# Eight-head gated linear recurrence and differential attention block with gated merge

A Trainium2 kernel in raw Bass, and a series of changes to it. Each change is traced through the code, then its result is given.

The kernel projects 528 tokens through weight sections split into a high part and a low residual, runs a gated recurrence branch and a differential attention branch for each of eight heads, and then merges and projects the result. The sync engine loads weight units into four slots, the scalar engine makes the high part and empties much of PSUM, the vector engine makes the residual and does the masks, rotation, maxima and normalisation, and the tensor engine walks 64 steps per head that mix projections with branch work. Heads 0 to 6 run in a loop on the scalar, vector and tensor engines and head 7 is written out after it. Counting semaphores order everything: `hg_done` rises 13 times and `at_done` 14 times per head, while `lo_ready`, `w_used` and `sec_taken` pace the weight units. The vector engine orders its own dependent instructions with `dve_own`, padded to 48 per head.

## The inputs

The reference program's inputs, by name, type and shape:

~~~text
x: float32 [1, 512, 1024]
meta_tokens: float32 [16, 1024]
norm_g: float32 [1, 1024]
w_in: float32 [1, 1024, 10240]
hg_lb_logits: float32 [2, 1024]
hg_norm_g: float32 [1, 128]
da_lambda: float32 [1, 4, 64]
da_norm_g: float32 [1, 128]
w_branch_a: float32 [1, 1024, 1024]
w_branch_b: float32 [1, 1024, 1024]
w_out: float32 [1, 1024, 1024]
final_g: float32 [1024]
~~~

## The kernel

This version passes the check below. Parts that the changes do not touch are left out, as marked.

~~~python
import numpy as np
import concourse.bass as bass
from concourse import mybir
F32 = mybir.dt.float32
F32R = mybir.dt.float32r
BF16 = mybir.dt.bfloat16
U32 = mybir.dt.uint32
ALU = mybir.AluOpType
ACT = mybir.ActivationFunctionType
AX = mybir.AxisListType
P = 128
D = 1024
SEQ = 512
META = 16
TOK = META + SEQ
KT = D // P
HEADS = D // P
CH = SEQ // P
NT = CH + 1
EPS = 1e-6
LAM_INIT = 0.2
DA_D = 64
SCALE = DA_D ** -0.5
ROPE_DIM = DA_D // 4
ROPE_THETA = 500000.0
NEG = -1e30
LEVELS = [1 << i for i in range(7)]
MASKED = 6
HQ, HF, HI, HZ, AQ, AK, AV, AZ, GA, GB = (i * D for i in range(10))
UNIT = 1024
SLOTS = 4
SECTIONS = 8
COLS = (HF, HQ, AK, AQ, HI, HZ, AV, AZ)
AHEAD = 4
T0 = SECTIONS * HEADS
T_UNITS = 4 * KT
O0 = T0 + T_UNITS
ALL_UNITS = O0 + 8
HG_STEPS = ["diag", "l1", "l2", "l4", "l8", "l16", "l32", "l64", "keys", "values", "sums", "out", "turn"]
AT_STEPS = ["s0", "s1", "values", "t0", "s2", "a0", "t1", "a1", "t2", "s3", "a2", "t3", "a3", "turn"]
HG, AT = len(HG_STEPS), len(AT_STEPS)
def constants():
    ident = np.eye(P, dtype=np.float32)
    q, k = np.arange(P)[:, None], np.arange(P)[None, :]
    bias = np.where(k <= q, np.float32(0), np.float32(NEG)).astype(np.float32)
    masks = np.zeros((P, MASKED, P // 2), np.uint32)
    s = np.arange(P)[:, None]
    j = np.arange(P // 2)[None, :]
    for i, m in enumerate(LEVELS[:MASKED]):
        t = (j // m) * 2 * m + m + j % m
        masks[:, i, :] = (s // (2 * m) == t // (2 * m)) & (s % (2 * m) < m)
    half = ROPE_DIM // 2
    inv = np.float32(ROPE_THETA) ** (-np.arange(half, dtype=np.float32) * np.float32(2.0) / np.float32(ROPE_DIM))
    ang = np.arange(TOK, dtype=np.float32)[None, :] * inv.astype(np.float32)[:, None]
    cos, sin = np.cos(ang), np.sin(ang)
    rope = np.zeros((P, 2, TOK), np.float32)
    rope[:, 0, :] = 1.0
    for c in (0, DA_D):
        rope[c:c + half, 0], rope[c + half:c + ROPE_DIM, 0] = cos, cos
        rope[c:c + half, 1], rope[c + half:c + ROPE_DIM, 1] = -sin, sin
    return {"c_ident": ident, "c_bias": bias, "c_masks": masks, "c_rope": rope}
def build(nc, x, meta_tokens, norm_g, w_in, lb_logits, hg_norm_g, da_lambda, da_norm_g,
          w_branch_a, w_branch_b, w_out, final_g, c_ident, c_bias, c_masks, c_rope, out):
# ... lines 64 to 68 left out
    w_out = w_out.rearrange("l (k p) n -> p (l k) n", p=P)
    def at(name, shape, dt, offset):
        size = int(np.prod(shape[1:])) * (2 if dt == BF16 else 4)
        return nc.alloc_sbuf_tensor_at(name, shape, dt, offset=offset), offset + (size + 31) // 32 * 32
    base = 16512
    uT_hi, o = at("uT_hi", [P, KT, TOK], F32R, base)
# ... lines 75 to 133 left out
    def cols(n):
        taken[0] += n
        return small[:, taken[0] - n:taken[0]]
# ... lines 137 to 141 left out
    ps = nc.alloc_psum_tensor("ps", [P, 8, 512], F32)
    def bank(i):
        return ps[:, i, :]
    B_HG, B_S, B_T, B_A = 3, 4, 6, 7
    PAIR = ps[:, 0:2, 0:TOK // 2]
# ... lines 147 to 172 left out
    def convert_hi(act, u, slot, loads):
        act.wait_ge(w_loaded[slot], 16 * loads)
        if not isinstance(u, int) or u >= SLOTS:
            act.wait_ge(w_used, u - SLOTS + 1)
        act.activation(w_hi[:, slot, :], w_raw[:, slot, :], ACT.Copy).then_inc(hi_ready, 1)
    def convert_lo(eng, u, slot):
        eng.wait_ge(hi_ready, u + 1)
        eng.tensor_tensor(w_lo[:, slot, :], w_raw[:, slot, :], w_hi[:, slot, :].bitcast(F32),
                          ALU.subtract).then_inc(lo_ready, 1)
    def hg(h, step):
        return HG * (h + 1) + HG_STEPS.index(step) + 1
    def atn(h, step):
        return AT * (h + 1) + AT_STEPS.index(step) + 1
    def n_keys(b):
        return META + (b + 1) * P
    block = nc.Block()
    with block:
        @block.sync
        def _(sp):
            def load(u, slot, src):
                if not isinstance(u, int):
                    sp.wait_ge(lo_ready, u - SLOTS + 1)
                    sp.sem_inc(slot_free, 1)
                elif u >= SLOTS:
                    sp.wait_ge(lo_ready, u - SLOTS + 1)
                sp.dma_start(w_raw[:, slot, :].rearrange("p (k n) -> p k n", k=src.shape[1]), src) \
                    .then_inc(w_loaded[slot], 16)
            def section(h, s, u, slot):
                load(u, slot, w_in[:, :, bass.ds(h * P + COLS[s], P)])
# ... lines 202 to 253 left out
        def _(pe):
            def three(dst, w, rhs, start, stop):
                pe.matmul(dst, w[0], rhs[0], start=start, stop=False, skip_group_check=True)
                pe.matmul(dst, w[0], rhs[1], start=False, stop=False, skip_group_check=True)
                return pe.matmul(dst, w[1], rhs[0], start=False, stop=stop, skip_group_check=True)
# ... lines 259 to 277 left out
            def groups(n, s, slot, ks):
                if ks[0] == 0:
                    pe.wait_ge(lo_ready, n + 1)
                    if not isinstance(n, int) or n >= 2:
                        pe.wait_ge(sec_taken, n - 1)
                for k in ks:
                    w = tuple(a[:, slot, k * P:(k + 1) * P] for a in (w_hi, w_lo))
                    if s % 2 == 0:
                        for b in range(2):
                            rhs = tuple(a[:, k, b * (TOK // 2):(b + 1) * (TOK // 2)] for a in (uT_hi, uT_lo))
                            last = three(PAIR[:, b, :], w, rhs, k == 0, k == KT - 1)
                    else:
                        rhs = tuple(a[:, k, META:TOK] for a in (uT_hi, uT_lo))
                        last = three(bank(2), w, rhs, k == 0, k == KT - 1)
                    if k == KT - 1:
                        last.then_inc(w_used, 1)
            def merge_gate(i, ks):
                n = T0 + i
                if ks[0] == 0:
                    pe.wait_ge(lo_ready, n + 1)
                    pe.wait_ge(sec_taken, n - 1)
                for k in ks:
                    w = tuple(a[:, i, k * P:(k + 1) * P] for a in (w_hi, w_lo))
                    rhs = tuple(a[:, k, META:TOK] for a in (uT_hi, uT_lo))
                    last = three(bank(0 if i % 2 == 0 else 2), w, rhs, k == 0, k == KT - 1)
                if ks[-1] == KT - 1:
                    last.then_inc(w_used, 1)
            for s in range(AHEAD):
                groups(s, s, s, range(KT))
            def level(h, e):
                dst = bank(B_HG)
                if e == 0:
                    pe.wait_ge(k_ready, h + 1)
                    pe.wait_ge(og_ready, 2 * h + 1)
                else:
                    if e >= 2:
                        pe.wait_ge(lvl_ready, 7 * h + e - 1)
                    pe.wait_ge(lvl_taken, 8 * h + e)
                if e == 7:
                    pe.wait_ge(sec_taken, SECTIONS * h + 5)
                    pe.transpose(dst[0:META, 256:256 + P], vT_a[:, 0:META], ident[:, :])
                for c in range(CH):
                    kc = kk[:, META + c * P:META + (c + 1) * P]
                    qc = qq[:, c * P:(c + 1) * P]
                    if e == 0:
                        mm = pe.matmul(dst[:, c * P:(c + 1) * P], kc, q_raw[:, c * P:(c + 1) * P],
                                       start=True, stop=True)
                    elif e <= MASKED:
                        m = LEVELS[e - 1]
                        second = qc.rearrange("p (b two m) -> p b two m", two=2, m=m)[:, :, 1, :]
                        mm = pe.matmul(dst[:, c * 64:(c + 1) * 64].rearrange("p (b m) -> p b m", m=m),
                                       kc, second, start=True, stop=True)
                    else:
                        mm = pe.matmul(dst[0:64, c * 64:(c + 1) * 64], kc[:, 0:64], qc[:, 64:128],
                                       start=True, stop=True)
                mm.then_inc(hg_done, 1)
            def keys_token_major(h):
                pe.wait_ge(lvl_ready, 7 * h + 7)
                pe.wait_ge(lvl_taken, 8 * h + 8)
                for c in range(CH - 1):
                    pe.transpose(bank(B_HG)[:, c * P:(c + 1) * P],
                                 kk[:, META + c * P:META + (c + 1) * P], ident[:, :])
                pe.transpose(bank(B_HG)[0:META, (CH - 1) * P:], kk[:, 0:META], ident[:, :]).then_inc(hg_done, 1)
            def values_token_major(vT, b, done):
                for c in range(CH):
                    mm = pe.transpose(bank(b)[:, c * P:(c + 1) * P],
                                      vT[:, META + c * P:META + (c + 1) * P], ident[:, :])
                mm.then_inc(done, 1)
            def state_sums(h):
                pe.wait_ge(va_ready, h + 1)
                g = bank(B_HG)
                for c in range(CH - 1):
                    pe.matmul(g[:, (c + 1) * P:(c + 2) * P], k_tok[:, c, :], v_a[:, c, :], start=True, stop=True)
                pe.matmul(g[:, 0:P], k_tok[0:META, CH - 1, :], v_a[0:META, CH, :], start=True, stop=True) \
                    .then_inc(hg_done, 1)
            def outputs(h):
                pe.wait_ge(st_ready, h + 1)
                for c in range(CH):
                    dst = bank(B_HG)[:, c * P:(c + 1) * P]
                    pe.matmul(dst, aa[:, c, :], v_a[:, c, :], start=True, stop=False)
                    mm = pe.matmul(dst, qq[:, c * P:(c + 1) * P], st[:, c, :], start=False, stop=True)
                mm.then_inc(hg_done, 1)
            def turn(h, branch, b, done):
                pe.wait_ge(on_ready, 2 * h + 1 + branch)
                for c in range(CH):
                    mm = pe.transpose(bank(b)[:, c * P:(c + 1) * P], on[:, c, :], ident[:, :])
                mm.then_inc(done, 1)
            def scores(h, b):
                if b == 0:
                    pe.wait_ge(rope_ready, h + 1)
                else:
                    pe.wait_ge(exp_done, 8 * h + 2 * b)
                if b == CH - 1:
                    pe.wait_ge(pT_ready, 4 * h + b)
                for comp in range(2):
                    rows = slice(comp * DA_D, (comp + 1) * DA_D)
                    q = qT[rows, b * P:(b + 1) * P]
                    n = n_keys(b)
                    if b < CH - 1:
                        at_k, dst = 0, bank(B_S + comp)[:, 0:n]
                    else:
                        at_k, dst = META, bank(B_S + comp)
                        if comp == 1:
                            pe.wait_ge(meta_scored, 2 * h + 1)
                        pe.matmul(bank(B_T)[:, comp * META:(comp + 1) * META], q, kT[rows, 0:META],
                                  start=True, stop=True).then_inc(meta_scored, 1)
                    w = n - P - at_k
                    pe.matmul(dst[:, 0:w], q, kT[rows, at_k:n - P], start=True, stop=True)
                    pe.matmul(dst[:, w:w + P], q, kT[rows, n - P:n], start=True, stop=False)
                    mm = pe.matmul(dst[:, w:w + P], ident_bf[:, :], bias_bf[:, :], start=False, stop=True)
                mm.then_inc(at_done, 1)
            def turn_probs(h, b):
                pe.wait_ge(p_ready, 4 * h + b + 1)
                p = e1[:, b % 2, :]
                if b == 0:
                    pe.wait_ge(vb_ready, h + 1)
                    pe.transpose(bank(B_T)[0:META, 256:256 + P], vT_b[:, 0:META], ident[:, :])
                else:
                    pe.wait_ge(pT_ready, 4 * h + b)
                for j in range(b + 1):
                    pe.transpose(bank(B_T)[:, j * P:(j + 1) * P], p[:, META + j * P:META + (j + 1) * P],
                                 ident[:, :])
                dst = bank(B_T if b < CH - 1 else B_A)[0:META, 3 * P:]
                pe.transpose(dst, p[:, 0:META], ident[:, :]).then_inc(at_done, 1)
            def attend(h, b):
                pe.wait_ge(pT_ready, 4 * h + b + 1)
                dst = bank(B_A)[:, b * P:(b + 1) * P]
                for j in range(b + 1):
                    pe.matmul(dst, pT[:, j, :], v_b[:, j, :], start=(j == 0), stop=False)
                pe.matmul(dst, pT[0:META, CH, :], v_b[0:META, CH, :], start=False, stop=True) \
                    .then_inc(at_done, 1)
            def head(h, last):
                for t in range(SECTIONS * KT):
                    p, g = t // KT, t % KT
                    if p < SECTIONS - AHEAD or not last:
                        groups(SECTIONS * h + AHEAD + p, (p + AHEAD) % SECTIONS, p % SLOTS, [g])
                    else:
                        merge_gate(p - 4, [g])
                    if t in (3, 6, 9, 12, 15, 18, 21, 24):
                        level(h, t // 3 - 1)
                    if t == 20:
                        scores(h, 0)
                    if t == 25:
                        scores(h, 1)
                    if t == 26:
                        keys_token_major(h)
                    if t == 27:
                        pe.wait_ge(sec_taken, SECTIONS * h + 7)
                        pe.wait_ge(og_ready, 2 * h + 2)
                        values_token_major(vT_b, B_T, at_done)
                    if t == 28:
                        pe.wait_ge(ktok_ready, h + 1)
                        values_token_major(vT_a, B_HG, hg_done)
                    if t == 29:
                        turn_probs(h, 0)
                    if t == 30:
                        scores(h, 2)
                    if t == 31:
                        state_sums(h)
                    if t == 32:
                        attend(h, 0)
                    if t == 34:
                        outputs(h)
                    if t == 35:
                        turn_probs(h, 1)
                    if t == 37:
                        attend(h, 1)
                    if t == 39:
                        turn(h, 0, B_HG, hg_done)
                    if t == 40:
                        turn_probs(h, 2)
                    if t == 42:
                        scores(h, 3)
                    if t == 43:
                        attend(h, 2)
                    if t == 49:
                        turn_probs(h, 3)
                    if t == 52:
                        attend(h, 3)
                    if t == 58:
                        turn(h, 1, B_T, at_done)
            with pe.Fori(0, HEADS - 1) as h:
                head(h, False)
            head(HEADS - 1, True)
            def product(u, slot, rhs, dst):
                pe.wait_ge(lo_ready, u + 1)
                for k in range(KT):
                    w = tuple(a[:, slot, k * P:(k + 1) * P] for a in (w_hi, w_lo))
                    last = three(dst, w, tuple(a[:, k, :] for a in rhs), k == 0, k == KT - 1)
                last.then_inc(w_used, 1)
            u_x = tuple(a[:, :, META:TOK] for a in (uT_hi, uT_lo))
            branches = (oa_hi, oa_lo), (ob_hi, ob_lo)
            pe.wait_ge(sec_taken, T0 + 4)
            pe.wait_ge(oglo_ready, 2 * HEADS)
            for d in range(2):
# ... lines 473 to 484 left out
            for j in range(2):
                for c in range(4):
                    pe.wait_ge(lo_ready, O0 + 4 * j + c + 1)
                    if j == 1 and c == 0:
                        pe.wait_ge(y_taken, 2 * KT)
                    if j == 0:
                        pe.wait_ge(mlo_ready, 2 * c + 2)
                    for t in range(CH):
                        for k in range(2):
                            mt = tuple(a[:, 2 * c + k, t * P:(t + 1) * P] for a in (m_hi, m_lo))
                            ws = tuple(a[:, c, 512 * k:512 * (k + 1)] for a in (w_hi, w_lo))
                            last = three(bank(4 * j + t), mt, ws, c == 0 and k == 0, c == 3 and k == 1)
                        if c == 3 and t < CH - 1:
                            last.then_inc(o_done, 1)
                    last.then_inc(w_used, 1)
        @block.scalar
        def _(act):
# ... lines 502 to 512 left out
            act.dma_start(masks[:, :, :], c_masks).then_inc(tables_in, 16)
            act.dma_start(rope[:, :, :], c_rope).then_inc(tables_in, 16)
            act.sem_inc(og_ready, 2)
            act.sem_inc(hg_done, HG)
# ... lines 517 to 520 left out
            def square_x(i):
                m = P if i < CH else META
                act.wait_ge(*((x_loaded[i], 16) if i < CH else (meta_in, 16)))
                if i > 0:
                    act.wait_ge(x_squared, i)
                act.activation(x_sq[0:m, :], x_in[0:m, i, :], ACT.Square, accum_out=ss[0:m, i:i + 1]) \
                    .then_inc(x_squared, 1)
            def turned_x(i):
                act.wait_ge(x_turned, i + 1)
                if i == CH:
                    act.activation(uT_hi[:, :, 0:META], bank(0)[:, 0:KT * META].rearrange("p (k t) -> p k t", k=KT),
                                   ACT.Copy).then_inc(u_ready_hi, 1)
                    return
                for g in range(2):
                    ins = act.activation(uT_hi[:, 4 * g:4 * g + 4, META + i * P:META + (i + 1) * P],
                                         bank(2 * i + g).rearrange("p (k t) -> p k t", k=4), ACT.Copy)
                ins.then_inc(u_ready_hi, 1)
# ... lines 538 to 555 left out
            def take(h, s):
                act.wait_ge(w_used, SECTIONS * h + s + 1)
                first = isinstance(h, int) and h == 0
                pair = lambda t: t.rearrange("p (b t) -> p b t", b=2)
                if s == 0:
                    act.wait_ge(hg_done, hg(h - 1, "keys"))
                    act.activation(pair(kk[:, :]), PAIR, ACT.Tanh, scale=0.5).then_inc(sec_taken, 1)
                elif s == 1:
                    act.wait_ge(hg_done, hg(h - 1, "diag"))
                    act.activation(q_raw[:, :], bank(2), ACT.Copy).then_inc(sec_taken, 1)
                elif s == 2:
                    act.wait_ge(at_done, atn(h - 1, "s3"))
                    act.activation(pair(kT[:, :]), PAIR, ACT.Copy).then_inc(sec_taken, 1)
                elif s == 3:
                    act.wait_ge(at_done, atn(h - 1, "s3"))
                    act.activation(qT[:, :], bank(2), ACT.Copy).then_inc(sec_taken, 1)
                elif s == 4:
                    act.wait_ge(hg_done, hg(h - 1, "values"))
                    act.activation(pair(vT_a[:, :]), PAIR, ACT.Copy).then_inc(sec_taken, 1)
                elif s == 6:
                    act.wait_ge(at_done, atn(h - 1, "t0"))
                    act.activation(pair(vT_b[:, :]), PAIR, ACT.Copy).then_inc(sec_taken, 1)
                else:
                    act.wait_ge(gate_ready, 2 * h + (2 if s == 5 else 3))
                    act.activation(th_z[:, :], bank(2), ACT.Tanh, scale=0.5)
                    act.activation(z_g[:, :], bank(2), ACT.Copy, scale=(gain_a if s == 5 else gain_b)) \
                        .then_inc(sec_taken, 1)
            for n in range(AHEAD):
                convert_hi(act, n + 3, (n + 3) % SLOTS, (n + 3) // SLOTS + 1)
                if n > 0:
                    take(0, n - 1)
            def square(h, branch, b, done, step):
                act.wait_ge(done, step)
                act.activation(sq[:, :, :].rearrange("p c d -> p (c d)"), bank(b), ACT.Square) \
                    .then_inc(o_squared, 1)
            def exps(h, b):
                act.wait_ge(nb_ready, 4 * h + b + 1)
                act.wait_ge(at_done, atn(h - 1, f"t{b + 2}") if b < 2 else atn(h, f"t{b - 2}"))
                n = n_keys(b)
                for comp in range(2):
                    e = (e1, e2)[comp][:, b % 2, :]
                    if b < CH - 1:
                        ins = act.activation(e[:, 0:n], bank(B_S + comp)[:, 0:n], ACT.Exp, bias=nb[:, comp:comp + 1],
                                             scale=SCALE, accum_out=lsum[:, comp:comp + 1])
                    else:
                        act.activation(e[:, 0:META], bank(B_T)[:, comp * META:(comp + 1) * META], ACT.Exp,
                                       bias=nb[:, comp:comp + 1], scale=SCALE, accum_out=lsum2[:, comp:comp + 1])
                        ins = act.activation(e[:, META:n], bank(B_S + comp), ACT.Exp, bias=nb[:, comp:comp + 1],
                                             scale=SCALE, accum_out=lsum[:, comp:comp + 1])
                    ins.then_inc(exp_done, 1)
            def probs_out(h, b):
                act.wait_ge(at_done, atn(h, f"t{b}"))
                if b == 0:
                    act.activation(v_b[0:META, CH, :], bank(B_T)[0:META, 256:256 + P], ACT.Copy)
                act.activation(pT[:, 0:b + 1, :].rearrange("p j q -> p (j q)"), bank(B_T)[:, 0:(b + 1) * P], ACT.Copy)
                act.activation(pT[0:META, CH, :], bank(B_T if b < CH - 1 else B_A)[0:META, 3 * P:], ACT.Copy) \
                    .then_inc(pT_ready, 1)
            def values_out(h, b, v, done, step, ready):
                act.wait_ge(done, step)
                act.activation(v[:, 0:CH, :].rearrange("p c d -> p (c d)"), bank(b), ACT.Copy).then_inc(ready, 1)
            def split_hi(h, branch):
                act.wait_ge(og_ready, 2 * h + 3 + branch)
                act.activation((oa_hi, ob_hi)[branch][:, bass.ds(h, 1), :].rearrange("p a t -> p (a t)"),
                               og[:, :], ACT.Copy).then_inc(oghi_ready, 1)
            def head(h, last):
                def period(p):
                    if p == 0:
                        take(h, 3)
                    elif p <= SECTIONS - AHEAD:
                        take(h, p + 3)
                    elif not last:
                        take(h + 1, p - 5)
                    else:
                        gate_out(p - 5)
                    u = SECTIONS * h + 7 + p
                    convert_hi(act, u, (7 + p) % SLOTS, 2 * h + (7 + p) // SLOTS + 1)
                period(0)
                period(1)
                period(2)
                exps(h, 0)
                period(3)
                exps(h, 1)
                act.wait_ge(hg_done, hg(h, "keys"))
                act.activation(k_tok[:, 0:CH - 1, :].rearrange("p c d -> p (c d)"), bank(B_HG)[:, 0:(CH - 1) * P],
                               ACT.Copy)
                act.activation(k_tok[0:META, CH - 1, :], bank(B_HG)[0:META, (CH - 1) * P:], ACT.Copy) \
                    .then_inc(ktok_ready, 1)
                values_out(h, B_T, v_b, at_done, atn(h, "values"), vb_ready)
                values_out(h, B_HG, v_a, hg_done, hg(h, "values"), va_ready)
                probs_out(h, 0)
                period(4)
                exps(h, 2)
                square(h, 0, B_HG, hg_done, hg(h, "out"))
                probs_out(h, 1)
                period(5)
                probs_out(h, 2)
                split_hi(h, 0)
                exps(h, 3)
                period(6)
                probs_out(h, 3)
                square(h, 1, B_A, at_done, atn(h, "a3"))
                period(7)
                split_hi(h, 1)
            def gate_out(i):
                act.wait_ge(w_used, T0 + i + 1)
                if i == 0:
                    act.wait_ge(on_ready, 2 * HEADS - 1)
                act.activation(tg[:, i, :], bank(0 if i % 2 == 0 else 2), ACT.Tanh, scale=0.5) \
                    .then_inc(sec_taken, 1)
            with act.Fori(0, HEADS - 1) as h:
                head(h, False)
            head(HEADS - 1, True)
            gate_out(3)
            def merge_hi(d):
                act.wait_ge(m_sum, d + 1)
                act.activation(m_hi[:, bass.ds(d, 1), :].rearrange("p a t -> p (a t)"), t_m[:, 0, :], ACT.Copy,
                               scale=0.5).then_inc(mhi_ready, 1)
            def ahead(u, at_u, loads):
                convert_hi(act, u, at_u % SLOTS, loads)
# ... lines 675 to 702 left out
        def _(dve):
            own = [0]
            def pre(ins):
                own[0] += 1
                ins.then_inc(v_pre, 1)
                return own[0]
            def norm_x(i):
                m = P if i < CH else META
                dve.wait_ge(x_rstd, i + 1)
                if i == 0:
                    dve.wait_ge(norm_in, 16)
                dve.scalar_tensor_tensor(x_in[0:m, i, :], x_in[0:m, i, :], rstd[0:m, i:i + 1], g_in[0:m, :],
                                         ALU.mult, ALU.mult).then_inc(x_normed, 1)
            def mean_x(i):
                m = P if i < CH else META
                dve.wait_ge(x_squared, i + 1)
                dve.tensor_scalar(ms[0:m, i:i + 1], ss[0:m, i:i + 1], 1.0 / D, EPS, ALU.mult, ALU.add) \
                    .then_inc(x_ms, 1)
            def turned_x(i):
                dve.wait_ge(u_ready_hi, i + 1)
                if i == CH:
                    dve.tensor_tensor(uT_lo[:, :, 0:META], bank(0)[:, 0:KT * META].rearrange("p (k t) -> p k t", k=KT),
                                      uT_hi[:, :, 0:META].bitcast(F32), ALU.subtract).then_inc(u_ready_lo, 1)
                    return
                for g in range(2):
                    lo, hi = (a[:, 4 * g:4 * g + 4, META + i * P:META + (i + 1) * P] for a in (uT_lo, uT_hi))
                    ins = dve.tensor_tensor(lo, bank(2 * i + g).rearrange("p (k t) -> p k t", k=4),
                                            hi.bitcast(F32), ALU.subtract)
                ins.then_inc(u_ready_lo, 1)
# ... lines 732 to 786 left out
            OWN = 48
            def head(h):
                count = [0]
                def chained():
                    dve.wait_ge(dve_own, OWN * h + count[0])
                def mark(ins):
                    count[0] += 1
                    ins.then_inc(dve_own, 1)
                def chain(ins):
                    mark(ins)
                    chained()
                def conv(p):
                    convert_lo(dve, SECTIONS * h + 7 + p, (7 + p) % SLOTS)
                def gate(branch):
                    dve.wait_ge(sec_taken, SECTIONS * h + 6 + 2 * branch)
                    dve.scalar_tensor_tensor((gate_a, gate_b)[branch][:, :], th_z[:, :], 1.0, z_g[:, :], ALU.add,
                                             ALU.mult).then_inc(gate_ready, 1)
                def next_level(m):
# ... lines 805 to 821 left out
                    dve.tensor_tensor(qv[:, :, 1, :], qv[:, :, 1, :],
                                      tq[:, :, 0:1].to_broadcast([P, nq, m]), ALU.mult).then_inc(lvl_ready, 1)
                    mark(dve.tensor_tensor(t_of[2 * m], tk[:, :, 0], tk[:, :, 1], ALU.mult))
                def take_level(e):
                    src = bank(B_HG)
                    if e == 0:
                        dve.wait_ge(hg_done, hg(h, "diag"))
                        dve.tensor_tensor(aa[:, :, :], src.rearrange("p (c t) -> p c t", c=CH),
                                          ident[:, :].rearrange("p (a t) -> p a t", a=1).to_broadcast([P, CH, P]),
                                          ALU.mult).then_inc(lvl_taken, 1)
                    elif e <= MASKED:
                        m = LEVELS[e - 1]
                        for c in range(CH):
                            dst = aa[:, c, :].rearrange("p (b two m) -> p b two m", two=2, m=m)[:, :, 1, :]
                            ins = dve.copy_predicated(
                                dst, masks[:, e - 1, :].rearrange("p (b m) -> p b m", m=m),
                                src[:, c * 64:(c + 1) * 64].rearrange("p (b m) -> p b m", m=m))
                        ins.then_inc(lvl_taken, 1)
                    else:
                        dve.tensor_copy(v_a[0:META, CH, :], src[0:META, 256:256 + P])
                        dve.tensor_copy(aa[0:64, :, 64:128],
                                        src[0:64, 0:CH * 64].rearrange("p (c t) -> p c t", c=CH)) \
                            .then_inc(lvl_taken, 1)
                def step_level(e):
                    next_level(LEVELS[e - 1])
                    take_level(e)
                def norm(branch, b):
                    dve.wait_ge(o_squared, 2 * h + branch + 1)
                    chain(dve.tensor_reduce(ss[:, 0:CH], sq[:, :, :], AX.X, ALU.add))
                    dve.tensor_scalar(ms[:, 0:CH], ss[:, 0:CH], 1.0 / P, EPS, ALU.mult, ALU.add) \
                        .then_inc(ms_ready, 1)
                    dve.wait_ge(rstd_ready, 2 * h + branch + 1)
                    r = rstd[:, 0:CH].rearrange("p (c a) -> p c a", a=1).to_broadcast([P, CH, P])
                    dve.tensor_tensor(on[:, :, :], bank(b).rearrange("p (c d) -> p c d", c=CH), r,
                                      ALU.mult).then_inc(on_ready, 1)
                def gated(branch):
                    dve.wait_ge(*((hg_done, hg(h, "turn")) if branch == 0 else (at_done, atn(h, "turn"))))
                    dve.wait_ge(oghi_ready, 2 * h + branch + 2)
                    dve.tensor_tensor(og[:, :], bank((B_HG, B_T)[branch]), (gate_a, gate_b)[branch][:, :], ALU.mult) \
                        .then_inc(og_ready, 1)
                def split_lo(branch):
                    hi, lo = ((oa_hi, oa_lo), (ob_hi, ob_lo))[branch]
                    dve.wait_ge(oghi_ready, 2 * h + branch + 3)
                    at_h = bass.ds(h, 1)
                    dve.tensor_tensor(lo[:, at_h, :].rearrange("p a t -> p (a t)"), og[:, :],
                                      hi[:, at_h, :].rearrange("p a t -> p (a t)").bitcast(F32), ALU.subtract) \
                        .then_inc(oglo_ready, 1)
                def rotate(t, lo):
                    n = t.shape[1]
                    swap = [i + 8 if i < 8 else i - 8 if i < 16 else i for i in range(32)]
                    chain(dve.stream_shuffle(shuf[:, 0:n], t, swap))
                    dve.tensor_tensor(t, t, rope[:, 0, lo:lo + n], ALU.mult)
                    chain(dve.tensor_tensor(shuf[:, 0:n], shuf[:, 0:n], rope[:, 1, lo:lo + n], ALU.mult))
                    return dve.tensor_tensor(t, t, shuf[:, 0:n], ALU.add)
                def row_max(b):
                    n = min(n_keys(b), 512)
                    dve.wait_ge(at_done, atn(h, f"s{b}"))
                    if b == CH - 1:
                        dve.tensor_reduce(mx2, bank(B_T)[:, 0:2 * META].rearrange("p (c n) -> p c n", c=2), AX.X,
                                          ALU.max)
                    chain(dve.tensor_reduce(mx, ps[:, B_S:B_S + 2, 0:n], AX.X, ALU.max))
                    if b == CH - 1:
                        chain(dve.tensor_tensor(mx, mx, mx2, ALU.max))
                    dve.tensor_scalar(nb, mx, -SCALE, None, ALU.mult).then_inc(nb_ready, 1)
                def probs(b):
                    n = n_keys(b)
                    a1, a2 = e1[:, b % 2, 0:n], e2[:, b % 2, 0:n]
                    dve.wait_ge(exp_done, 8 * h + 2 * b + 2)
                    if b == CH - 1:
                        chain(dve.tensor_tensor(lsum, lsum, lsum2, ALU.add))
                    chain(dve.reciprocal(rl, lsum))
                    dve.tensor_tensor(rl[:, 1:2], rl[:, 1:2], neg_lam, ALU.mult)
                    chain(dve.tensor_scalar(a1, a1, rl[:, 0:1], None, ALU.mult))
                    dve.scalar_tensor_tensor(a1, a2, rl[:, 1:2], a1, ALU.mult, ALU.add).then_inc(p_ready, 1)
                hcol = bass.ds(h, 1)
                dve.wait_ge(sec_taken, SECTIONS * h + 2)
                dve.wait_ge(hg_done, hg(h - 1, "out"))
                dve.tensor_scalar(f[:, :], kk[:, :], f_mul[:, hcol], f_add[:, hcol], ALU.mult, ALU.add)
                chain(dve.tensor_scalar(kk[:, :], kk[:, :], f_neg[:, hcol], f_mul[:, hcol], ALU.mult, ALU.add))
                dve.tensor_tensor(qq[:, :], q_raw[:, :], f[:, META:], ALU.mult).then_inc(k_ready, 1)
                conv(0)
                take_level(0)
                dve.wait_ge(sec_taken, SECTIONS * h + 3)
                step_level(1)
                mark(rotate(kT[:, :], 0))
                step_level(2)
                conv(1)
                dve.wait_ge(sec_taken, SECTIONS * h + 4)
                step_level(3)
                rotate(qT[:, :], META).then_inc(rope_ready, 1)
                step_level(4)
                step_level(5)
                conv(2)
                step_level(6)
                gate(0)
                row_max(0)
                step_level(7)
                probs(0)
                conv(3)
                row_max(1)
                probs(1)
                dve.wait_ge(hg_done, hg(h, "sums"))
                chain(dve.tensor_copy(st[:, 0, :], bank(B_HG)[:, 0:P]))
                for c in range(CH - 1):
                    ins = dve.scalar_tensor_tensor(st[:, c + 1, :], st[:, c, :], t_of[128][:, c:c + 1],
                                                   bank(B_HG)[:, (c + 1) * P:(c + 2) * P], ALU.mult, ALU.add)
                    if c < CH - 2:
                        chain(ins)
                    else:
                        ins.then_inc(st_ready, 1)
                row_max(2)
                conv(4)
                norm(0, B_HG)
                probs(2)
                gated(0)
                gate(1)
                conv(5)
                split_lo(0)
                row_max(3)
                probs(3)
                conv(6)
                norm(1, B_A)
                conv(7)
                gated(1)
                split_lo(1)
                assert count[0] <= OWN, count
                if count[0] < OWN:
                    dve.sem_inc(dve_own, OWN - count[0])
            with dve.Fori(0, HEADS - 1) as h:
                head(h)
            head(HEADS - 1)
            def merge(d, last_u, gates, banks):
                dve.wait_ge(mlo_ready, d) if not isinstance(d, int) or d > 0 else None
                for b in range(2):
                    dve.wait_ge(w_used, last_u + b)
                    dve.scalar_tensor_tensor(t_m[:, b, :], gates[:, b, :], 1.0, bank(banks + b),
                                             ALU.add, ALU.mult).then_inc(y_taken, 1)
                dve.wait_ge(y_taken, 2 * d + 2)
                dve.tensor_tensor(t_m[:, 0, :], t_m[:, 0, :], t_m[:, 1, :], ALU.add).then_inc(m_sum, 1)
            def merge_lo(d):
                dve.wait_ge(mhi_ready, d + 1)
                at_d = bass.ds(d, 1)
                dve.scalar_tensor_tensor(m_lo[:, at_d, :].rearrange("p a t -> p (a t)"), t_m[:, 0, :], 0.5,
                                         m_hi[:, at_d, :].rearrange("p a t -> p (a t)").bitcast(F32),
                                         ALU.mult, ALU.subtract).then_inc(mlo_ready, 1)
# ... lines 967 to 985 left out
            def add_x(j, t):
                if t < CH - 1:
                    dve.wait_ge(o_done, (CH - 1) * j + t + 1)
                else:
                    dve.wait_ge(w_used, O0 + 4 * j + 4)
                dve.tensor_tensor(y_out[:, t, 512 * j:512 * (j + 1)], bank(4 * j + t),
                                  x_res[:, t, 512 * j:512 * (j + 1)], ALU.add).then_inc(o_taken, 1)
            def mean(t):
                dve.wait_ge(o_sq, CH + t + 1)
                dve.tensor_tensor(ss[:, t:t + 1], ss[:, t:t + 1], ss2[:, t:t + 1], ALU.add).then_inc(o_own, 1)
                dve.wait_ge(o_own, t + 1)
                dve.tensor_scalar(ms[:, t:t + 1], ss[:, t:t + 1], 1.0 / D, EPS, ALU.mult, ALU.add).then_inc(o_ms, 1)
            def finish(t):
                dve.wait_ge(o_rstd, t + 1)
                dve.scalar_tensor_tensor(y_out[:, t, :], y_out[:, t, :], rstd[:, t:t + 1], g_fin[:, :], ALU.mult,
                                         ALU.mult).then_inc(y_ready, 1)
# ... lines 1002 to 1012 left out
_INS = ["x", "meta_tokens", "norm_g", "w_in", "hg_lb_logits", "hg_norm_g", "da_lambda", "da_norm_g",
        "w_branch_a", "w_branch_b", "w_out", "final_g"]
def kernel(**inputs):
# ... lines 1016 to 1021 left out
    for name, a in laid.items():
        arrays[f"in_{name}"] = a
        args.append(nc.dram_tensor(f"in_{name}", a.shape, mybir.dt.from_np(a.dtype), kind="ExternalInput").ap())
    args.append(nc.dram_tensor("out_0", (1, SEQ, D), F32, kind="ExternalOutput").ap())
# ... lines 1026 to 1029 left out
~~~

## The check

Each version is built for the chip and then run in the instruction-level simulator with its race detector on. The run must end, and the outputs must be finite and agree with the reference within bounds. A version can fail by a data race (a PSUM bank conflict among them), a semaphore race, a deadlock, NaN or inf, wrong values, a read of memory that it has not written, or a refusal by the build. The simulator fills memory that was never written with NaN and refuses most reads of bytes that still belong to an earlier tile.

## Change 1, to the kernel above

~~~diff
--- before.py
+++ after.py
@@ -640,6 +640,7 @@
                                ACT.Copy)
                 act.activation(k_tok[0:META, CH - 1, :], bank(B_HG)[0:META, (CH - 1) * P:], ACT.Copy) \
                     .then_inc(ktok_ready, 1)
+                exps(h, 1)
                 values_out(h, B_T, v_b, at_done, atn(h, "values"), vb_ready)
                 values_out(h, B_HG, v_a, hg_done, hg(h, "values"), va_ready)
                 probs_out(h, 0)
~~~

The scalar engine's `head` gains a call of `exps(h, 1)` after the `k_tok` copies, besides the one before the wait on `hg(h, "keys")`. Two things are to be checked: whether the increments of `exp_done` per head match the `8 * h` counts that `scores` and `probs` wait for, and whether every write of `e1`, `e2` and `lsum` for block 1 is ordered against `probs(1)`.

Per head `exps` runs for blocks 0, 1, 1, 2 and 3, and each call raises `exp_done` by two: 10 against the 8 that the waits assume. In head 0 the count is already 8 after `exps(0, 2)`, so `probs(3)` no longer waits for `exps(0, 3)`. That fault lies later in the head than the repeated call.

Both calls for block 1 write `e1[:, 1, 0:272]`, the same part of `e2`, and `lsum`. The second waits for the same `nb_ready` 4h + 2 and `at_done` 14h + 12. `row_max(1)` follows `conv(3)`, so `nb_ready` covers scalar work only through `convert_hi` of `period(3)`. The `keys` wait rests on `step_level(7)`, which is earlier. The Trainium skill's page "VectorE: DVE Perf Modes" reports a ScalarE result read stale by the next op without a semaphore, so queue order is not completion.

The second call's first activation therefore races with the first call's write of `e1`. `probs(1)`, released in head 0 by the first call, can be scaling those bytes too, so a chip would be harmed.

Verdict: it fails with a data race.

Result: the version failed with a data race.

~~~text
RaceCondition: Single-core race (core 0)
WRITE(e1_87) without proper synchronization with prior op WRITE(e1_87) which is Activation instruction #49, but this WRITE is only synchronized with Activation instructions through #48.
Prior Instruction I-2223 : ACT Activation wait:S[at_done]>=R[Activation_tmp_2220] out=[dt.float32@e1_87_set+528:[[1056, 128], [1, 272]], dt.float32@small_68_set+100:[[128, 128], [1, 1]]] in=[dt.float32@ps_set+2048:[[4096, 128], [1, 272]], dt.float32@small_68_set+98:[[128, 128], [1, 1]], 0.125, 0] func=ActivationFunctionType.Exp  update:S[exp_done]++1
[cut]
~~~

## Change 2, to the kernel above

~~~diff
--- before.py
+++ after.py
@@ -39,6 +39,8 @@
 HG_STEPS = ["diag", "l1", "l2", "l4", "l8", "l16", "l32", "l64", "keys", "values", "sums", "out", "turn"]
 AT_STEPS = ["s0", "s1", "values", "t0", "s2", "a0", "t1", "a1", "t2", "s3", "a2", "t3", "a3", "turn"]
 HG, AT = len(HG_STEPS), len(AT_STEPS)
+HG_AT = dict(zip(HG_STEPS, (3, 6, 9, 12, 15, 18, 21, 24, 27, 29, 32, 35, 40)))
+AT_AT = dict(zip(AT_STEPS, (20, 25, 28, 30, 31, 33, 36, 38, 41, 43, 44, 50, 53, 58)))
 def constants():
     ident = np.eye(P, dtype=np.float32)
     q, k = np.arange(P)[:, None], np.arange(P)[None, :]
@@ -413,15 +415,15 @@
                         groups(SECTIONS * h + AHEAD + p, (p + AHEAD) % SECTIONS, p % SLOTS, [g])
                     else:
                         merge_gate(p - 4, [g])
-                    if t in (3, 6, 9, 12, 15, 18, 21, 24):
-                        level(h, t // 3 - 1)
-                    if t == 20:
-                        scores(h, 0)
-                    if t == 25:
-                        scores(h, 1)
-                    if t == 26:
+                    for e in range(8):
+                        if t == HG_AT[HG_STEPS[e]]:
+                            level(h, e)
+                    for b in range(2):
+                        if t == AT_AT[f"s{b}"]:
+                            scores(h, b)
+                    if t == HG_AT["keys"]:
                         keys_token_major(h)
-                    if t == 27:
+                    if t == AT_AT["values"]:
                         pe.wait_ge(sec_taken, SECTIONS * h + 7)
                         pe.wait_ge(og_ready, 2 * h + 2)
                         values_token_major(vT_b, B_T, at_done)
@@ -634,12 +636,12 @@
                 period(2)
                 exps(h, 0)
                 period(3)
-                exps(h, 1)
                 act.wait_ge(hg_done, hg(h, "keys"))
                 act.activation(k_tok[:, 0:CH - 1, :].rearrange("p c d -> p (c d)"), bank(B_HG)[:, 0:(CH - 1) * P],
                                ACT.Copy)
                 act.activation(k_tok[0:META, CH - 1, :], bank(B_HG)[0:META, (CH - 1) * P:], ACT.Copy) \
                     .then_inc(ktok_ready, 1)
+                exps(h, 1)
                 values_out(h, B_T, v_b, at_done, atn(h, "values"), vb_ready)
                 values_out(h, B_HG, v_a, hg_done, hg(h, "values"), va_ready)
                 probs_out(h, 0)
@@ -866,13 +868,17 @@
                     dve.tensor_tensor(lo[:, at_h, :].rearrange("p a t -> p (a t)"), og[:, :],
                                       hi[:, at_h, :].rearrange("p a t -> p (a t)").bitcast(F32), ALU.subtract) \
                         .then_inc(oglo_ready, 1)
-                def rotate(t, lo):
+                def swap_pairs(t):
+                    swap = [i + 8 if i < 8 else i - 8 if i < 16 else i for i in range(32)]
+                    mark(dve.stream_shuffle(shuf[:, 0:t.shape[1]], t, swap))
+                def turn_pairs(t, lo):
                     n = t.shape[1]
-                    swap = [i + 8 if i < 8 else i - 8 if i < 16 else i for i in range(32)]
-                    chain(dve.stream_shuffle(shuf[:, 0:n], t, swap))
+                    chained()
                     dve.tensor_tensor(t, t, rope[:, 0, lo:lo + n], ALU.mult)
-                    chain(dve.tensor_tensor(shuf[:, 0:n], shuf[:, 0:n], rope[:, 1, lo:lo + n], ALU.mult))
-                    return dve.tensor_tensor(t, t, shuf[:, 0:n], ALU.add)
+                    mark(dve.tensor_tensor(shuf[:, 0:n], shuf[:, 0:n], rope[:, 1, lo:lo + n], ALU.mult))
+                def add_pairs(t):
+                    chained()
+                    return dve.tensor_tensor(t, t, shuf[:, 0:t.shape[1]], ALU.add)
                 def row_max(b):
                     n = min(n_keys(b), 512)
                     dve.wait_ge(at_done, atn(h, f"s{b}"))
@@ -899,27 +905,30 @@
                 dve.tensor_scalar(f[:, :], kk[:, :], f_mul[:, hcol], f_add[:, hcol], ALU.mult, ALU.add)
                 chain(dve.tensor_scalar(kk[:, :], kk[:, :], f_neg[:, hcol], f_mul[:, hcol], ALU.mult, ALU.add))
                 dve.tensor_tensor(qq[:, :], q_raw[:, :], f[:, META:], ALU.mult).then_inc(k_ready, 1)
+                dve.wait_ge(sec_taken, SECTIONS * h + 3)
                 conv(0)
+                swap_pairs(kT[:, :])
                 take_level(0)
-                dve.wait_ge(sec_taken, SECTIONS * h + 3)
+                turn_pairs(kT[:, :], 0)
+                dve.wait_ge(sec_taken, SECTIONS * h + 4)
                 step_level(1)
-                mark(rotate(kT[:, :], 0))
+                mark(add_pairs(kT[:, :]))
                 step_level(2)
+                swap_pairs(qT[:, :])
+                step_level(3)
+                turn_pairs(qT[:, :], META)
+                step_level(4)
+                add_pairs(qT[:, :]).then_inc(rope_ready, 1)
+                step_level(5)
                 conv(1)
-                dve.wait_ge(sec_taken, SECTIONS * h + 4)
-                step_level(3)
-                rotate(qT[:, :], META).then_inc(rope_ready, 1)
-                step_level(4)
-                step_level(5)
+                step_level(6)
+                row_max(0)
+                probs(0)
+                step_level(7)
+                row_max(1)
                 conv(2)
-                step_level(6)
+                probs(1)
                 gate(0)
-                row_max(0)
-                step_level(7)
-                probs(0)
-                conv(3)
-                row_max(1)
-                probs(1)
                 dve.wait_ge(hg_done, hg(h, "sums"))
                 chain(dve.tensor_copy(st[:, 0, :], bank(B_HG)[:, 0:P]))
                 for c in range(CH - 1):
@@ -930,14 +939,15 @@
                     else:
                         ins.then_inc(st_ready, 1)
                 row_max(2)
+                norm(0, B_HG)
+                conv(3)
+                probs(2)
                 conv(4)
-                norm(0, B_HG)
-                probs(2)
                 gated(0)
                 gate(1)
+                row_max(3)
+                split_lo(0)
                 conv(5)
-                split_lo(0)
-                row_max(3)
                 probs(3)
                 conv(6)
                 norm(1, B_A)
~~~

The rotation is split into `swap_pairs`, `turn_pairs` and `add_pairs` spread among the levels, `exps(h, 1)` follows the `k_tok` copies, and several vector and tensor steps move. Two things are to be checked: whether `shuf` keeps one rotation's data, ordered by `dve_own`, until its `add_pairs`, and whether the waits of the three engines, with `gate(0)` and the `conv` calls later, form no cycle.

`swap_pairs` marks the shuffle into `shuf`. `turn_pairs` opens with `chained()`, which waits for every mark so far, and marks its product into `shuf`; `add_pairs` chains again before reading it. The shuffle of `qT` comes after `mark(add_pairs(kT[:, :]))` and after `step_level(2)`, whose `chained()` waits for that mark; whole levels already part the two rotations in the kernel above. `shuf` thus holds one rotation until it is added. The marks stay three for `kT` and two for `qT`.

`add_pairs(qT[:, :])` follows `step_level(4)`, fed at `t == 15`, and releases `scores(h, 0)` at 20. `probs(0)` and `step_level(7)` then admit the keys at 27, `k_tok`, `exps(h, 1)`, `probs(1)` and `gate(0)`, which `take(h, 7)` awaits only in the later `period(4)`.

Period p of the tensor engine waits for `lo_ready` 8h + 5 + p, supplied by `conv(p - 3)`. `conv(2)` precedes `probs(1)` and is needed at 40. `conv(3)` follows `norm(0)`, fed by `outputs` at 34, and is needed at 48. `row_max(3)` needs step 42, which `probs(2)` and `probs_out(h, 2)` already admit. Every wait points backward, so no cycle closes.

Verdict: it passes the check.

Result: the version passed the check.

## Change 3, on top of change 2

~~~diff
--- before.py
+++ after.py
@@ -371,22 +371,27 @@
                     pe.wait_ge(exp_done, 8 * h + 2 * b)
                 if b == CH - 1:
                     pe.wait_ge(pT_ready, 4 * h + b)
+                n = n_keys(b)
+                at_k = 0 if b < CH - 1 else META
+                w = n - P - at_k
+                half = [slice(comp * DA_D, (comp + 1) * DA_D) for comp in range(2)]
+                q = [qT[r, b * P:(b + 1) * P] for r in half]
+                def meta(comp):
+                    return pe.matmul(bank(B_T)[:, comp * META:(comp + 1) * META], q[comp],
+                                     kT[half[comp], 0:META], start=True, stop=True)
+                if b == CH - 1:
+                    meta(0).then_inc(meta_scored, 1)
                 for comp in range(2):
-                    rows = slice(comp * DA_D, (comp + 1) * DA_D)
-                    q = qT[rows, b * P:(b + 1) * P]
-                    n = n_keys(b)
-                    if b < CH - 1:
-                        at_k, dst = 0, bank(B_S + comp)[:, 0:n]
-                    else:
-                        at_k, dst = META, bank(B_S + comp)
-                        if comp == 1:
-                            pe.wait_ge(meta_scored, 2 * h + 1)
-                        pe.matmul(bank(B_T)[:, comp * META:(comp + 1) * META], q, kT[rows, 0:META],
-                                  start=True, stop=True).then_inc(meta_scored, 1)
-                    w = n - P - at_k
-                    pe.matmul(dst[:, 0:w], q, kT[rows, at_k:n - P], start=True, stop=True)
-                    pe.matmul(dst[:, w:w + P], q, kT[rows, n - P:n], start=True, stop=False)
-                    mm = pe.matmul(dst[:, w:w + P], ident_bf[:, :], bias_bf[:, :], start=False, stop=True)
+                    pe.matmul(bank(B_S + comp)[:, 0:w], q[comp], kT[half[comp], at_k:n - P], start=True, stop=True)
+                for comp in range(2):
+                    pe.matmul(bank(B_S + comp)[:, w:w + P], q[comp], kT[half[comp], n - P:n],
+                              start=True, stop=False)
+                if b == CH - 1:
+                    pe.wait_ge(meta_scored, h + 1)
+                    meta(1)
+                for comp in range(2):
+                    mm = pe.matmul(bank(B_S + comp)[:, w:w + P], ident_bf[:, :], bias_bf[:, :],
+                                   start=False, stop=True)
                 mm.then_inc(at_done, 1)
             def turn_probs(h, b):
                 pe.wait_ge(p_ready, 4 * h + b + 1)
@@ -427,36 +432,23 @@
                         pe.wait_ge(sec_taken, SECTIONS * h + 7)
                         pe.wait_ge(og_ready, 2 * h + 2)
                         values_token_major(vT_b, B_T, at_done)
-                    if t == 28:
+                    if t == HG_AT["values"]:
                         pe.wait_ge(ktok_ready, h + 1)
                         values_token_major(vT_a, B_HG, hg_done)
-                    if t == 29:
-                        turn_probs(h, 0)
-                    if t == 30:
-                        scores(h, 2)
-                    if t == 31:
+                    if t == HG_AT["sums"]:
                         state_sums(h)
-                    if t == 32:
-                        attend(h, 0)
-                    if t == 34:
+                    if t == HG_AT["out"]:
                         outputs(h)
-                    if t == 35:
-                        turn_probs(h, 1)
-                    if t == 37:
-                        attend(h, 1)
-                    if t == 39:
+                    if t == HG_AT["turn"]:
                         turn(h, 0, B_HG, hg_done)
-                    if t == 40:
-                        turn_probs(h, 2)
-                    if t == 42:
-                        scores(h, 3)
-                    if t == 43:
-                        attend(h, 2)
-                    if t == 49:
-                        turn_probs(h, 3)
-                    if t == 52:
-                        attend(h, 3)
-                    if t == 58:
+                    for b in range(CH):
+                        if t == AT_AT[f"t{b}"]:
+                            turn_probs(h, b)
+                        if b >= 2 and t == AT_AT[f"s{b}"]:
+                            scores(h, b)
+                        if t == AT_AT[f"a{b}"]:
+                            attend(h, b)
+                    if t == AT_AT["turn"]:
                         turn(h, 1, B_T, at_done)
             with pe.Fori(0, HEADS - 1) as h:
                 head(h, False)
~~~

`scores` groups its matmuls by kind with one `meta_scored` increment per head, and the remaining tensor steps take their positions from `HG_AT` and `AT_AT`. Two things are to be checked: whether the moved steps keep the counting order of `hg_done` and `at_done` without a cycle of waits, and whether the wait `h + 1` keeps `meta(0)` and `meta(1)` from writing `B_T` together.

`AT_AT` holds 20, 25, 28, 30, 31, 33, 36, 38, 41, 43, 44, 50, 53, 58, and `HG_AT` ends 27, 29, 32, 35, 40. Both ascend in the order of their step lists and each step is called once, so `at_done` and `hg_done` rise 14 and 13 times in the counted order.

The moves put `state_sums` and the first `turn` behind the `groups` waits at 32 and 40. At 32 these are `lo_ready` 8h + 9 from `conv(1)` and `sec_taken` 8h + 7 from `take(h, 6)`. At 40 they are 8h + 10 from `conv(2)` and 8h + 8 from `take(h, 7)`, released by `gate(0)`. The vector engine does all its part before waiting for `sums`. `conv(3)`, needed at 48, precedes `gated(0)`. No circle forms.

`meta(0)` runs once per head and brings `meta_scored` from `h` to `h + 1` on completion. `meta(1)` uses rows 64:128 against 0:64, a different row tile in the same bank `B_T`, and sits behind that wait. The two writes are never in flight together.

Verdict: it passes the check.

Result: the version passed the check.
